# A change to a kernel

A Trainium2 kernel in raw Bass. Each change is traced through the code before it is run; then its result is given, and at the end why.

## The inputs

From the reference program:

~~~python
D_MODEL = 2048
BATCH = 1
SEQ = 256
DEPTH = 2
HEAD_DIM = 128
N_MIX_HEADS = D_MODEL // HEAD_DIM
A_HEADS = 3 * N_MIX_HEADS // 4
A_WIDTH = A_HEADS * HEAD_DIM
B_GROUPS = N_MIX_HEADS - A_HEADS
B_GROUP_DIM = HEAD_DIM
B_WIDTH = B_GROUPS * B_GROUP_DIM
EVEN_IN_WIDTH = 3 * A_WIDTH + B_WIDTH
DILATED_CONFIGS = ((128, 1), (512, 4), (2048, 16))
C_HEADS = D_MODEL // (2 * HEAD_DIM)
C_QK_WIDTH = C_HEADS * 2 * HEAD_DIM
C_V_DIM = 2 * HEAD_DIM
ODD_IN_WIDTH = 2 * C_QK_WIDTH + C_HEADS * C_V_DIM
D_FF = 4 * D_MODEL
NUM_BUCKETS = 32
MAX_DISTANCE = 1024
BIAS_HEADS = A_HEADS + C_HEADS
Q_BLOCK = 128
NORM_EPS = 1e-6
NEG_INF = -1e30
N_EVEN = (DEPTH + 1) // 2
N_ODD = DEPTH // 2
kernel_name = "hybrid_dilated_fourier_diffattn_encoder"
_drawn_inputs = setup_inputs
def setup_inputs(seed: int = 0) -> dict:
    key = jax.random.key(seed)
    ks = jax.random.split(key, 20)
    f32 = jnp.float32
    nrm = lambda k, shape, s: jax.random.normal(k, shape, f32) * s
    return {
        'x': nrm(ks[0], (BATCH, SEQ, D_MODEL), 1.0),
        'norm_mix_g': 1.0 + nrm(ks[1], (DEPTH, D_MODEL), 0.02),
        'norm_ffn_g': 1.0 + nrm(ks[2], (DEPTH, D_MODEL), 0.02),
        'norm_final_g': 1.0 + nrm(ks[3], (D_MODEL,), 0.02),
        'rel_bias_table': nrm(ks[4], (NUM_BUCKETS, BIAS_HEADS), 0.3),
        'w_in_even': nrm(ks[5], (N_EVEN, D_MODEL, EVEN_IN_WIDTH), D_MODEL ** -0.5),
        'w_fnet': nrm(ks[6], (N_EVEN, B_GROUPS, B_GROUP_DIM, B_GROUP_DIM), B_GROUP_DIM ** -0.5),
        'w_out_even': nrm(ks[7], (N_EVEN, D_MODEL, D_MODEL), D_MODEL ** -0.5),
        'w_qkv_odd': nrm(ks[8], (N_ODD, D_MODEL, ODD_IN_WIDTH), D_MODEL ** -0.5),
        'lambda_q1': nrm(ks[9], (N_ODD, HEAD_DIM), 0.1),
        'lambda_k1': nrm(ks[10], (N_ODD, HEAD_DIM), 0.1),
        'lambda_q2': nrm(ks[11], (N_ODD, HEAD_DIM), 0.1),
        'lambda_k2': nrm(ks[12], (N_ODD, HEAD_DIM), 0.1),
        'subln_g': 1.0 + nrm(ks[13], (N_ODD, C_V_DIM), 0.02),
        'w_out_odd': nrm(ks[14], (N_ODD, D_MODEL, D_MODEL), D_MODEL ** -0.5),
        'w_ff1': nrm(ks[15], (DEPTH, D_MODEL, D_FF), D_MODEL ** -0.5),
        'w_ff2': nrm(ks[16], (DEPTH, D_FF, D_MODEL), 0.5 * D_FF ** -0.5),
    }
def setup_inputs(seed=0):
    import zlib
    import numpy as np
    out = dict(_drawn_inputs(seed))
    spreads = {}
    factors = {'norm_mix_g': 3.287,
     'norm_ffn_g': 3.589,
     'norm_final_g': 8.68,
     'lambda_q1': 3.092,
     'subln_g': 35.814,
     'lambda_q2': 3.531}
    for name, (base, spread) in spreads.items():
        noise = np.random.default_rng([zlib.crc32(name.encode()), seed]).standard_normal(out[name].shape)
        drawn = base * np.exp(spread * noise) if base else spread * noise
        out[name] = __import__('jax').numpy.asarray(drawn.astype(out[name].dtype))
    for name, factor in factors.items():
        out[name] = (out[name] * factor).astype(out[name].dtype)
    return out
~~~

## The kernel

This version passes the check below. Parts that the changes do not touch are left out, as marked.

~~~python
from contextlib import ExitStack
import math
import numpy as np
import concourse.bass as bass
from concourse import mybir
F32 = mybir.dt.float32
F32R = mybir.dt.float32r
ALU = mybir.AluOpType
ACT = mybir.ActivationFunctionType
AX_X = mybir.AxisListType.X
P = 128
D = 2048
SEQ = 256
KT = D // P
QT = SEQ // P
A_HEADS, GROUPS, C_HEADS = 12, 4, 8
HEADS = A_HEADS + C_HEADS
BUCKETS = 32
FF_CHUNKS = 4
EPS = 1e-6
SCALE = 1.0 / math.sqrt(P)
# ... lines 22 to 29 left out
COL_GROUPS = D // WIDE
# ... lines 31 to 34 left out
CHUNK_OF = {lo: c for c, (lo, hi) in enumerate(CHUNKS)}
WARM = 9
# ... lines 37 to 43 stand in the diff
    return U_QKV1 + 4 + 6 * min(h, LEAN1) + 4 * max(h - LEAN1, 0)
U_OUT0 = OPEN + 3 * A_HEADS
U_FF0 = U_OUT0 + KT
U_QKV1 = U_FF0 + 2 * KT * FF_CHUNKS
U_OUT1 = U_QKV1 + 6 * C_HEADS
U_FF1 = U_OUT1 + KT
UNITS = U_FF1 + 2 * KT * FF_CHUNKS
MIX_HEAD0 = A_HEADS - GROUPS
W_FF0 = 2 * A_HEADS + GROUPS
# ... lines 53 to 66 left out
G_OUT1 = G_FF0 + COL_GROUPS * FF_CHUNKS
G_FF1 = G_OUT1 + COL_GROUPS
G_LAST = G_FF1 + COL_GROUPS * (FF_CHUNKS - 1)
# ... lines 70 to 83 left out
def trunk(nc, first_x, x_fm, x_tok, opening, weights, final_gain, subln, lambdas, positions, w_fnet,
          channel_dft, position_dft, identity, out):
    ctx = ExitStack()
    with ctx:
# ... lines 88 to 123 left out
        ident = sb("ident", [P, P])
# ... lines 125 to 139 left out
        probs = logits
# ... lines 141 to 152 left out
        row_inv = sb("row_inv", [P, 2, QT])
        lam_inv = sb("lam_inv", [P, QT])
        part0, o_norm = pos_dft[:, 0, :, :], pos_dft[:, 1, :, :]
        attn = sb("attn", [P, QT, SEQ])
        attn_t = sb("attn_t", [P, 2, QT, SEQ], F32R)
# ... lines 158 to 163 stand in the diff
        o_sum, o_mean, o_inv = (o_stats[:, i, :] for i in range(3))
        acc = [pb(f"acc{i}", [P, 2 * SEQ]) for i in range(2)]
# ... lines 166 to 178 left out
        attn_store = nc.dram_tensor("attn_store", (P, 2 * SEQ), F32, kind="Internal").ap()
# ... lines 180 to 205 left out
        pt_ready, pt_copied, pt_split = sem("pt_ready"), sem("pt_copied"), sem("pt_split")
        attn_blocked, attn_stored, attn_turned = sem("attn_blocked"), sem("attn_stored"), sem("attn_turned")
# ... lines 208 to 225 left out
        def load_bias(eng, landed, line_head, first, last):
            for t in range(QT):
                src = bass.AP(bias_line.tensor, line_head * LINE + P * t, [[1, P], [LINE, last - first], [1, SEQ]])
                eng.dma_start(bias[:, first:last, t, :], src).then_inc(landed, 16)
        def store_rows(eng, t, lo, hi):
            eng.dma_start(out.rearrange("(t p) d -> p t d", p=P)[:, t, lo:hi], y[:, t, lo:hi]).then_inc(y_stored, 16)
# ... lines 232 to 242 stand in the diff
            return source.rearrange("p t (a j c) -> p t a j c", a=QT, j=QUADS)
        def turned_tile(flat, j):
            return flat.rearrange("p (i t a r) -> p a t i r", i=QUADS, t=QT, a=QT)[:, j, :, :, :]
        def turned_rows(flat, kt):
            return turned_tile(flat, kt)[:, ::-1, ::-1, ::-1]
        def token_blocks(tile):
            return tile.rearrange("p (t i r) -> p t i r", t=QT, i=QUADS)
        def out_of(h, j):
            return turned_tile(turned_out, j) if h < VECTOR1 else attn_flat[:, j * SEQ:(j + 1) * SEQ]
        def head_out(tile, h):
            return token_blocks(tile) if h < VECTOR1 else tile
# ... lines 254 to 289 left out
        def _(pool):
# ... lines 291 to 294 left out
            pool.dma_start(ident[:], identity).then_inc(small_landed, 16)
# ... lines 296 to 310 left out
            def exchange_attn(n):
                k = vector_turns(n)
# ... lines 313 to 319 stand in the diff
                spread_quadrants(attn_store, turned_attn, attn_turned)
            def exchange_output(h):
# ... lines 322 to 328 left out
                spread_quadrants(out_store, turned_out, out_turned)
            def output_inverse(h):
# ... lines 331 to 336 stand in the diff
                if h < VECTOR1:
                    exchange_attn(A_HEADS + h)
                output_inverse(h)
                if h < VECTOR1:
# ... lines 341 to 349 left out
        def _(act):
# ... lines 351 to 364 left out
            def narrow(u, w, o=0, ow=0, before=(), first=(), second=()):
                for step in before:
                    step()
                split_hi(2 * u + 4, o)
                for step in first:
                    step()
                copy_cross(u, w, o, ow)
                split_hi(2 * u + 5, o)
                for step in second:
                    step()
            def quarter(u, o=0, before=(), first=(), second=(), split=True):
                for step in before:
                    step()
                if split:
                    split_hi(2 * u + 4, o)
                for step in first:
                    step()
                if split:
                    split_hi(2 * u + 5, o)
                for step in second:
                    step()
# ... lines 386 to 404 left out
            def values_hi(layer, group, count):
# ... lines 406 to 417 left out
            def exps(m, s, heads_before):
                def step():
                    act.wait_ge(neg_ready, s + 1)
                    act.wait_ge(attn_ready, QT * heads_before)
                    for t in range(QT):
                        act.activation(probs[:, m, t, :], logits[:, m, t, :], ACT.Exp, bias=neg_max[:, m, t:t + 1],
                                       accum_out=row_sum[:, m, t:t + 1]).then_inc(exp_done, 1)
                return step
            def copy_attn(n):
                def step():
                    act.wait_ge(o_ready, n)
                    if by_vector(n):
                        act.wait_ge(attn_turned, 16 * QUADS * (vector_turns(n) + 1))
                        for kt in range(QT):
                            ins = act.activation(token_blocks(attn_t[:, 0, kt, :]), turned_rows(turned_attn, kt), ACT.Copy)
                        ins.then_inc(pt_copied, 1)
                    else:
                        act.wait_ge(pt_ready, tensor_turns(n) + 1)
                        act.activation(attn_t[:, 0, :, :], ps_attn_t[:, :, ::-1], ACT.Copy).then_inc(pt_copied, 1)
                return step
# ... lines 438 to 476 left out
            def copy_maps():
                act.wait_ge(map_ready, 1)
                act.activation(ch_map[:, :, 0, :], ps_o[:].rearrange("p (g e) -> p g e", g=GROUPS), ACT.Copy)
                act.activation(ch_map[:, :, 1, :], attn_flat.rearrange("p (g e) -> p g e", g=GROUPS), ACT.Copy
# ... lines 481 to 484 left out
            def hi_att0(h):
                def step():
                    act.wait_ge(o_ready, h + 1)
                    act.activation(mid[:, h, 0:SEQ], ps_o[:, 0:SEQ], ACT.Copy).then_inc(mid_hi, 1)
                return step
            def copy_mixed(g):
                def step():
                    act.wait_ge(mix1_ready, g + 1)
                    act.wait_ge(mix2_ready, g)
                    act.activation(mixed[:, 0, :], ps_scores[1][:, 0, :], ACT.Copy).then_inc(mix_copied, 1)
                return step
            def hi_mix(g):
                def step():
                    act.wait_ge(mix2_ready, g + 1)
                    act.activation(mid[:, A_HEADS + g, 0:SEQ], ps_aux[:, 0:SEQ], ACT.Copy).then_inc(mid_hi, 1)
                return step
            for h in range(A_HEADS):
                u, w, g = head0_unit(h), head0_narrow(h), h - MIX_HEAD0
                if h == 0:
                    narrow(u, w, before=[values_hi(0, 0, 0)])
# ... lines 505 to 513 stand in the diff
                    last = h % V_HEADS0 == V_HEADS0 - 1
                    group = h // V_HEADS0 + 1
                    quarter(u + 2, first=[exps(0, h, h)],
                            second=([copy_maps, exp_lambdas] if h == 0 else []) +
                            ([values_hi(0, group, group)] if last else []))
            def wide_stage(u0, g0, n, last=()):
                for g in range(COL_GROUPS):
                    for q in range(4):
                        u = u0 + 4 * g + q
                        if g == 0:
                            quarter(u, **last[q])
                        elif q == 0:
                            quarter(u, first=[squares(n, g0 + g - 1, g - 1)])
                        elif q == 1:
                            quarter(u, first=[turned_hi(n, g - 1)])
                        else:
# ... lines 530 to 536 stand in the diff
                def step():
                    act.wait_ge(inv_ready, (N_FFN0, N_FFN1)[J >= UP_GROUPS] + 1)
                    act.wait_ge(hidden_turned, QUADS * J + QUADS * oJ)
# ... lines 540 to 557 left out
            def up_group(J, u, g, m, n, o=0, oJ=0, om=0):
                start = [squares(n, groups_before(n) - 1, COL_GROUPS - 1)] if n is not None else []
                before = [turned_hi(n, COL_GROUPS - 1)] if n is not None else []
                if g:
                    before = [hi_hidden(J - 1, g - 1, oJ)]
# ... lines 563 to 573 left out
            def o_squares(h):
                def step():
                    act.wait_ge(o_ready, A_HEADS + h + 1)
                    if h:
                        act.wait_ge(osq_done, QT * h)
                    else:
                        act.wait_ge(sq_done, SQUARES * (N_MIX1 + 1))
                    for t in range(QT):
                        act.activation(o_sq[:, t, :], ps_o[:, t * SEQ:(t + 1) * SEQ], ACT.Square,
                                       accum_out=o_sum[:, t:t + 1]).then_inc(osq_done, 1)
                return step
            def hi_att1(h):
                def step():
                    if h < VECTOR1:
                        act.wait_ge(out_turned, 16 * QUADS * (h + 1))
                    else:
                        act.wait_ge(ot_ready, h - VECTOR1 + 1)
                    for j in range(2):
                        act.activation(head_out(mid[:, 2 * h + j, 0:SEQ], h), out_of(h, j), ACT.Copy,
                                       scale=sub_gain[:, j:j + 1]).then_inc(mid_hi, 1)
                return step
# ... lines 595 to 597 left out
            quarter(U_QKV1 + 3, second=[values_hi(1, 0, 3)])
            for h in range(C_HEADS):
                u, w, n, s = head1_unit(h), head1_narrow(h), A_HEADS + h, A_HEADS + 2 * h
                lean_before = h - 1 >= LEAN1
                last_values = [values_hi(1, VALUES_LAST, 3 + VALUES_LAST)] if h == LEAN1 else []
                if h == 0:
                    narrow(u, w)
# ... lines 605 to 627 stand in the diff
                        dict(before=[o_squares(end)], first=[hi_att1(end)]), none))
            feed_forward(act, 1, up_group, down_group)
            for g in range(COL_GROUPS):
                for q in range(4):
# ... lines 632 to 634 left out
                    elif g and q == 0:
                        first = [squares(N_FINAL, G_LAST + g - 1, g - 1)]
                    quarter(u, first=first, split=u + 2 < UNITS)
            last = COL_GROUPS - 1
            for t, rows in enumerate(Y_ACT):
                act.wait_ge(x_done, QT * (G_LAST + last) + t + 1)
                square_tokens(SQUARES * N_FINAL + QT * last + t, t, last)
                act.wait_ge(inv_ready, N_FINAL + t + 1)
                act.wait_ge(y_gained, QT * last)
# ... lines 644 to 648 left out
        def _(dve):
# ... lines 650 to 654 left out
            def narrow(u, w, evac, o=0, before=(), first=(), second=()):
                for step in before:
                    step()
                split_lo(2 * u + 4, o)
                for step in first:
                    step()
                evac()
                split_lo(2 * u + 5, o)
                for step in second:
                    step()
            def quarter(u, o=0, before=(), first=(), second=(), split=True):
                for step in before:
                    step()
                if split:
                    split_lo(2 * u + 4, o)
                for step in first:
                    step()
                if split:
                    split_lo(2 * u + 5, o)
                for step in second:
                    step()
# ... lines 676 to 694 left out
            def fourier_part(w, g):
                def step():
# ... lines 697 to 699 left out
                    dve.scalar_tensor_tensor(u_t, summed, 1.0, rstd[:], ALU.mult, ALU.mult).then_inc(scaled, 1)
# ... lines 701 to 707 left out
            def lo_gx(n, k, source, hi_to):
                dve.wait_ge(gx_hi, KT * n + hi_to + 1)
                dve.scalar_tensor_tensor(gx[:, k, SEQ:], source, gain[:, n, bass.ts(k, 1)],
                                         gx[:, k, 0:SEQ].bitcast(F32), ALU.mult, ALU.subtract).then_inc(gx_ready, 1)
# ... lines 712 to 717 left out
            def turn_x(n, group, g, i):
                def step():
# ... lines 720 to 722 left out
                    elif n == N_FFN0:
                        dve.wait_ge(mix1_ready, GROUPS)
# ... lines 725 to 758 left out
            def values_lo(layer, group, count):
                def step():
                    for t in range(QT):
                        v = v_of(group)
                        dve.wait_ge(v_hi_ready, QT * count + t + 1)
                        dve.scalar_tensor_tensor(v[:, 1, t, :], v_banks[layer][t], rstd_col[:, t:t + 1],
                                                 v[:, 0, t, :].bitcast(F32), ALU.mult, ALU.subtract
                                                 ).then_inc(v_split, 1)
                return step
            def score_rows(m, s, exps_before, head):
                def step():
# ... lines 770 to 775 stand in the diff
                    dve.tensor_reduce(row_max[:, m, :], logits[:, m, :, :], AX_X, ALU.max).then_inc(max_done, 1)
                    dve.wait_ge(max_done, s + 1)
                    dve.tensor_scalar(neg_max[:, m, :], row_max[:, m, :], -1.0, None, ALU.mult
                                      ).then_inc(neg_ready, 1)
                return step
            def lo_attn(n):
                def step():
                    dve.wait_ge(pt_copied, n + 1)
                    if by_vector(n):
                        for kt in range(QT):
                            ins = dve.tensor_tensor(token_blocks(attn_t[:, 1, kt, :]), turned_rows(turned_attn, kt),
                                                    token_blocks(attn_t[:, 0, kt, :].bitcast(F32)), ALU.subtract)
                        ins.then_inc(pt_split, 1)
                    else:
                        dve.tensor_tensor(attn_t[:, 1, :, :], ps_attn_t[:, :, ::-1], attn_t[:, 0, :, :].bitcast(F32),
                                          ALU.subtract).then_inc(pt_split, 1)
                return step
# ... lines 793 to 797 left out
            dve.tensor_scalar(gx[:, 0, 0:SEQ], summed, gain[:, N_MIX0, 0:1], None, ALU.mult).then_inc(gx_hi, 1)
# ... lines 799 to 803 left out
            dve.tensor_tensor(lam_prod[:], lam_in[:, 0:4:2], lam_in[:, 1:4:2], ALU.mult).then_inc(lam_steps, 1)
            dve.tensor_scalar(sub_gain[:], sub_gain_in[:], 1.0 - LAMBDA_INIT, None, ALU.mult).then_inc(lam_steps, 1)
# ... lines 806 to 825 left out
            def normalise(h):
                def step():
                    dve.wait_ge(exp_done, QT * (h + 1))
                    if h:
# ... lines 830 to 839 stand in the diff
                def step():
                    k = vector_turns(n)
# ... lines 842 to 848 stand in the diff
                def step():
                    dve.wait_ge(mid_hi, MADE0[tile] + 1)
# ... lines 851 to 853 left out
            def lo_att0(h):
                return lo_part(h, ps_o[:, 0:SEQ])
            def lo_mix(g):
                return lo_part(A_HEADS + g, ps_aux[:, 0:SEQ])
# ... lines 858 to 862 left out
            for h in range(A_HEADS):
# ... lines 864 to 866 left out
                to_q, to_k = heads_part(w, q, 2 * h, SCALE), heads_part(w + 1, k, 2 * h + 1)
                if h == 0:
                    narrow(u, w, to_q, before=[values_lo(0, 0, 0)], first=[token_rstd(N_MIX0)])
# ... lines 870 to 881 stand in the diff
                    last = h % V_HEADS0 == V_HEADS0 - 1
                    group = h // V_HEADS0 + 1
                    quarter(u + 2, first=softmax, second=[values_lo(0, group, group)] if last else [])
            def wide_stage(u0, g0, n, banks, last):
                for g in range(COL_GROUPS):
                    for q in range(4):
                        u, group = u0 + 4 * g + q, g0 + g
                        if g == 0 and q < 3:
                            quarter(u, **last[q])
                        elif q == 3:
                            quarter(u, first=[add_group(u, group, g, banks), turn_x(n, group, g, 0)],
                                    second=[turn_x(n, group, g, 1)])
                        elif q == 0:
                            quarter(u, first=[turn_x(n, group - 1, g - 1, 2)], second=[turn_x(n, group - 1, g - 1, 3)])
                        elif q == 1:
# ... lines 897 to 899 left out
            def norm_end(n):
                group, g = groups_before(n) - 1, COL_GROUPS - 1
                return (dict(first=[token_stats(n), turn_x(n, group, g, 2)], second=[turn_x(n, group, g, 3)]),
# ... lines 903 to 909 stand in the diff
                    dve.wait_ge(squared, QT * (J + 1) + QT * oJ)
                    if J % UP_GROUPS:
# ... lines 912 to 927 left out
            def hidden_end(J, g, m, oJ=0, om=0):
                return (dict(first=[turn_hidden(J, m, 2, oJ, om)], second=[turn_hidden(J, m, 3, oJ, om)]),
                        dict(first=[lo_hidden(g, m, om)]))
            def up_group(J, u, g, m, n, o=0, oJ=0, om=0):
# ... lines 932 to 934 left out
                elif n is not None:
# ... lines 936 to 950 left out
            def combine(h):
                def step():
# ... lines 953 to 955 left out
                    dve.reciprocal(row_inv[:], row_sum[:]).then_inc(soft_steps, 1)
# ... lines 957 to 963 left out
                    if h and by_vector(A_HEADS + h - 1):
                        dve.wait_ge(attn_blocked, vector_turns(A_HEADS + h))
                    else:
                        dve.wait_ge(pt_ready, tensor_turns(A_HEADS + h))
                    for t in range(QT):
                        dve.scalar_tensor_tensor(attn[:, t, :], probs[:, 1, t, :], lam_inv[:, t:t + 1],
                                                 part0[:, t, :], ALU.mult, ALU.add).then_inc(attn_ready, 1)
                return step
            def head_norm(h):
                def step():
# ... lines 974 to 979 left out
                    elif h:
                        dve.wait_ge(ot_ready, h - VECTOR1)
                    for t in range(QT):
                        dve.tensor_scalar(o_norm[:, t, :], ps_o[:, t * SEQ:(t + 1) * SEQ], o_inv[:, t:t + 1], None,
                                          ALU.mult).then_inc(onorm_ready, 1)
                return step
            def lo_att1(h):
                def step():
                    dve.wait_ge(mid_hi, MID_ATT1 + 2 * (h + 1))
                    for j in range(2):
                        lo, hi = head_out(mid[:, 2 * h + j, SEQ:], h), head_out(mid[:, 2 * h + j, 0:SEQ], h).bitcast(F32)
                        source = out_of(h, j)
                        for part in range(QT) if h < VECTOR1 else (slice(0, SEQ),):
                            ins = dve.scalar_tensor_tensor(lo[:, part], source[:, part], sub_gain[:, j:j + 1], hi[:, part],
                                                           ALU.mult, ALU.subtract)
                        ins.then_inc(mid_ready, 1)
                return step
            def turn_output(h):
                def step():
                    dve.wait_ge(onorm_ready, QT * (h + 1))
                    if h:
                        dve.wait_ge(out_stored, 16 * h)
                    dve.transpose(blocks_out(out_blocks), blocks_in(o_norm)).then_inc(out_blocked, 1)
                return step
            def scores1(m, h):
                return score_rows(m, A_HEADS + 2 * h + m, QT * A_HEADS + 4 * h, h)
# ... lines 1006 to 1009 left out
            quarter(U_QKV1 + 3, second=[values_lo(1, 0, 3)])
            dve.wait_ge(bias_second, 16 * QT)
            dve.wait_ge(lam_steps, 4)
            for h in range(C_HEADS):
                u, w, n = head1_unit(h), head1_narrow(h), 2 * A_HEADS + 4 * h
                lean_before = h - 1 >= LEAN1
                to_qa, to_ka = heads_part(w, q, n, SCALE), heads_part(w + 1, k, n + 1)
                to_qb, to_kb = heads_part(w + 2, q, n + 2, SCALE), heads_part(w + 3, k, n + 3)
                last_values = [values_lo(1, VALUES_LAST, 3 + VALUES_LAST)] if h == LEAN1 else []
                if h == 0:
                    narrow(u, w, to_qa, first=[token_rstd(N_MIX1)])
# ... lines 1021 to 1044 stand in the diff
                        dict(before=[head_norm(end)], first=[lo_att1(end)])))
            dve.wait_ge(qk_ready, 2 * A_HEADS + 4 * C_HEADS)
            feed_forward(dve, 1, up_group, down_group)
            end = hidden_end(2 * UP_GROUPS - 1, COL_GROUPS - 1, MID_FF1 + KT * FF_CHUNKS - TILES)
            def gained(t, g):
                dve.wait_ge(x_done, QT * (G_LAST + g) + t + 1)
                dve.tensor_tensor(y[:, t, columns(g)], x[:, t, columns(g)], gain_row[:, columns(g)], ALU.mult
# ... lines 1052 to 1058 left out
            for g in range(COL_GROUPS):
                for part in range(4):
# ... lines 1061 to 1063 left out
                    elif u < UNITS - 2:
                        quarter(u, first=[add_group(u, G_LAST + g, g, ffn_banks)] if part == 3 else [],
                                second=[gain_group(g - 1)] if g and part == 0 else [])
            last = COL_GROUPS - 1
            for t in range(QT):
                dve.wait_ge(*((first_rows_done, G_LAST + COL_GROUPS), (last_rows_done, 1))[t])
                dve.tensor_tensor(x[:, t, columns(last)], x[:, t, columns(last)], ffn_banks[last][t], ALU.add
                                  ).then_inc(x_done, 1)
                gained(t, last)
                dve.wait_ge(sq_done, SQUARES * N_FINAL + QT * last + t + 1)
# ... lines 1074 to 1076 left out
                dve.wait_ge(y_gained, QT * last + t + 1)
# ... lines 1078 to 1082 left out
        def _(pe):
            def narrow_half(n, w, kts, o=0, hooks=None):
                hooks = hooks or {}
# ... lines 1086 to 1099 left out
            def narrow(u, w, o=0, ow=0, hooks=({}, {})):
                if w > 1:
                    pe.wait_ge(acc_free, w - 1 + ow)
                narrow_half(2 * u, w, FIRST, o, hooks[0])
                narrow_half(2 * u + 1, w, SECOND, o, hooks[1])
# ... lines 1105 to 1122 left out
            def quarter(u, q, operand, banks, done, o=0, free=(), tiles=None, middle=(), late=(), after=(),
                        order=range(KT)):
                for part in range(2):
                    if tiles is not None:
                        ready, count = tiles
                        pe.wait_ge(ready, count + 4 * q + 2 * part + 2)
                    wide_half(2 * u + part, part, q, operand, banks, o, free if part == q == 0 else (),
                              late if part else (), done if part == 1 and q == 3 else None, order)
                    for step in after if part else middle:
                        step()
# ... lines 1133 to 1143 left out
            def spread(n):
                def step():
                    pe.wait_ge(inv_ready, n + 1)
                    for t in range(QT):
                        ins = pe.matmul(spread_bank[(N_MIX0, N_MIX1).index(n)][:, t * P:(t + 1) * P],
                                        rstd_col[:, t:t + 1].to_broadcast([P, P]), ident[:], start=True, stop=True)
# ... lines 1150 to 1155 left out
            def scores(m, qk, read):
                def step():
                    pe.wait_ge(qk_ready, qk)
                    if read:
                        pe.wait_ge(scores_read, read)
                    for t in range(QT):
                        ins = split_matmul(ps_scores[m][:, t, :], lambda a: q_t[:, a, t * P:(t + 1) * P],
                                           lambda b: k_t[:, b, :], True, True)
                    ins.then_inc(scores_ready, 1)
                return step
            def turn_attn(n):
                def step():
                    pe.wait_ge(attn_ready, QT * (n + 1))
                    if n == 0:
# ... lines 1170 to 1181 stand in the diff
                def step():
                    group, part = h // V_HEADS0, h % V_HEADS0
# ... lines 1184 to 1188 left out
                    for kt in range(QT):
                        ins = split_matmul(ps_o[:, 0:SEQ], lambda a: v[:, a, kt, part * P:(part + 1) * P],
                                           lambda b: attn_t[:, b, kt, :], kt == 0, kt == QT - 1)
                    ins.then_inc(o_ready, 1)
                return step
            def mix_channels(g):
# ... lines 1195 to 1205 left out
            def mix_positions(g):
# ... lines 1207 to 1238 left out
            for kt in range(KT):
                w, w_rest = hi_open[:, kt % OPEN_RING, :], lo_open[:, kt % OPEN_RING, :]
                hi, lo = ([gx[:, kt, a * SEQ + t * P:a * SEQ + (t + 1) * P] for t in range(QT)] for a in range(2))
                pe.wait_ge(gx_hi, kt + 1)
                pe.wait_ge(open_hi, kt + 1)
                for t in range(QT):
                    pe.matmul(v_banks[0][t], hi[t], w, start=kt == 0, stop=False)
                pe.wait_ge(gx_ready, kt + 1)
                for t in range(QT):
                    pe.matmul(v_banks[0][t], lo[t], w, start=False, stop=False)
                pe.wait_ge(open_lo, kt + 1)
                for t in range(QT):
                    ins = pe.matmul(v_banks[0][t], hi[t], w_rest, start=False, stop=kt == KT - 1)
                    if t == 0 and kt == KT - 1:
                        ins.then_inc(v_first_done, 1)
                ins.then_inc(open_used, 1)
                if kt == 1:
                    bias_rows()
            pe.wait_ge(small_landed, 16 * 3)
            for h in range(A_HEADS):
                u, w, g = head0_unit(h), head0_narrow(h), h - MIX_HEAD0
                if h == 0:
                    narrow(u, w, hooks=({}, {4: [token_sums]}))
# ... lines 1262 to 1278 stand in the diff
                    for q in range(4):
                        u, tiles = u0 + 4 * g + q, (mid_ready, m) if g == 0 else None
                        extra = hooks[q] if g == 0 else none
# ... lines 1282 to 1294 left out
            wide_stage(U_OUT0, G_OUT0, out_banks,
                       ((bank_read(v_split, QT * A_HEADS // V_HEADS0), narrow_free(W_FF0 - 1)),
                        (bank_read(scores_read, A_HEADS), bank_read(mix_copied, GROUPS)),
                        both(QT * (G_OUT0 + 1)), both(QT * (G_OUT0 + 2))),
                       MID_ATT0, (dict(late=[mix_channels(GROUPS - 1), turn_attn(A_HEADS - 1)], after=[mix_positions(GROUPS - 1)]),
                                  dict(middle=[attend0(A_HEADS - 1)]), none, none), ORDER0)
# ... lines 1301 to 1325 left out
            def attend1(h):
# ... lines 1327 to 1339 left out
            def turn_output(h):
                def step():
                    pe.wait_ge(onorm_ready, QT * (h + 1))
                    for j in range(2):
                        for t in range(QT):
                            ins = pe.transpose(attn_flat[:, j * SEQ + t * P:j * SEQ + (t + 1) * P],
                                               o_norm[:, t, j * P:(j + 1) * P], ident[:])
                    ins.then_inc(ot_ready, 1)
                return step
            def scores1(m, h):
                return scores(m, 2 * A_HEADS + 4 * h + 2 * m + 2, A_HEADS + 2 * h)
            def values1(group, u, q, **hooks):
                values_quarter(1, group, 3 + group if group else 0, u, q, **hooks)
# ... lines 1353 to 1358 left out
            values1(0, U_QKV1 + 2, 2, tiles=tiles, after=[spread(N_MIX1)])
            values1(0, U_QKV1 + 3, 3, tiles=tiles)
            for h in range(C_HEADS):
                u, w = head1_unit(h), head1_narrow(h)
                lean_before = h - 1 >= LEAN1
                if h == 0:
                    narrow(u, w)
# ... lines 1366 to 1372 stand in the diff
                if lean_before:
# ... lines 1374 to 1380 stand in the diff
                    values1(group_v, u + 4, part, middle=[scores1(1, h)])
                    values1(group_v, u + 5, part + 1)
            end = C_HEADS - 1
            wide_stage(U_OUT1, G_OUT1, out_banks,
# ... lines 1385 to 1387 left out
                       MID_ATT1, (dict(middle=[scores1(1, end)]),
                                  dict(late=[turn_attn(HEADS - 1)], after=[attend1(end)]),
                                  dict(after=[turn_output(end)]), none))
            feed_forward(pe, 1, up_group, down_group)
            wide_stage(UNITS - KT, G_LAST, ffn_banks, last_free(G_LAST), MID_FF1 + KT * (FF_CHUNKS - 1))
# ... lines 1393 to 1405 left out
def feed_forward(eng, layer, up_group, down_group):
    u0, g0 = (U_FF0, U_FF1)[layer], (G_FF0, G_FF1)[layer]
    m0, j0 = (MID_FF0, MID_FF1)[layer], layer * UP_GROUPS
    def up(chunk, c=0):
        u, m, J = u0 + 2 * KT * chunk, m0 + KT * chunk, j0 + COL_GROUPS * chunk
        n = (N_FFN0, N_FFN1)[layer]
        for g in range(COL_GROUPS):
            up_group(J + g, u + 4 * g, g, m + TILES * g, n if chunk == g == 0 else None,
                     2 * KT * c, COL_GROUPS * c, KT * c)
    def down(chunk, c=0):
        u, m = u0 + 2 * KT * chunk + KT, m0 + KT * (chunk + 1) - TILES
        G, J = g0 + COL_GROUPS * chunk, j0 + COL_GROUPS * (chunk + 1) - 1
        for g in range(COL_GROUPS):
# ... lines 1419 to 1427 stand in the diff
        return list(w.reshape(KT, P, w.shape[1] // P, P).transpose(2, 1, 0, 3).reshape(-1, P, KT * P))
    def group(w, col, order=range(KT)):
# ... lines 1430 to 1433 left out
    def mlp(w1, w2):
        parts = []
        for c in range(FF_CHUNKS):
# ... lines 1437 to 1448 left out
    for h in range(C_HEADS):
        units += [t[2 * h], t[n + 2 * h], t[2 * h + 1], t[n + 2 * h + 1]]
        if h < LEAN1:
# ... lines 1452 to 1476 left out
    return onehot, a_head_row, channel, position, np.eye(P, dtype=np.float32)
# ... lines 1478 to 1507 left out
~~~

## The check

Each version is built for the chip and then run in the instruction-level simulator with its race detector on. The run must end, and the outputs must be finite and agree with the reference within bounds. A version can fail by a data race, a semaphore race, a deadlock, NaN or inf, wrong values, a read of memory that it has not written, or a refusal by the build. The simulator fills memory that was never written with NaN and refuses most reads of bytes that still belong to an earlier tile.

## Change 1, to the kernel above

~~~diff
--- before.py
+++ after.py
@@ -37,7 +37,7 @@
 V_HEADS0, V_HEADS1 = 4, 2
 LEAN1 = C_HEADS - V_HEADS1
 VALUES_LAST = C_HEADS // V_HEADS1 - 1
-VECTOR1 = LEAN1
+VECTOR0, VECTOR1 = A_HEADS - 2, LEAN1
 def head0_unit(h):
     return OPEN + 3 * h
 def head1_unit(h):
@@ -158,6 +158,7 @@
         hidden_tok = bias[:, C_HEADS:C_HEADS + 2, :, :].rearrange("p a t k -> p a (t k)")
         hidden_blocks = hidden_tok.rearrange("p t (k j c) -> p t k j c", j=QUADS, c=QUAD)
         turned_attn = sb("turned_attn", [P, 2 * SEQ])
+        attn_blocks0 = attn[:].rearrange("p t k -> p (t k)")
         attn_blocks1, out_blocks, turned_out = (bias[:, C_HEADS + i, :, :].rearrange("p t k -> p (t k)") for i in range(3))
         o_sq = mixed
         o_stats = sb("o_stats", [P, 3, QT])
@@ -232,11 +233,13 @@
         def columns(g):
             return slice(g * WIDE, (g + 1) * WIDE)
         def by_vector(n):
-            return A_HEADS <= n < A_HEADS + VECTOR1
+            return 0 < n <= VECTOR0 or A_HEADS <= n < A_HEADS + VECTOR1
         def vector_turns(n):
-            return min(max(n - A_HEADS, 0), VECTOR1)
+            return min(max(n - 1, 0), VECTOR0) + min(max(n - A_HEADS, 0), VECTOR1)
         def tensor_turns(n):
             return n - vector_turns(n)
+        def attn_of(n):
+            return probs[:, 0, :, :] if n < A_HEADS else attn[:]
         def blocks_out(flat):
             return flat.rearrange("p (j t a r) -> p t a j r", j=QUADS, t=QT, a=QT)
         def blocks_in(source):
@@ -313,7 +316,7 @@
                 pool.wait_ge(attn_blocked, k + 1)
                 if k:
                     pool.wait_ge(attn_turned, 16 * QUADS * k)
-                pool.dma_start(attn_store, attn_blocks1).then_inc(attn_stored, 16)
+                pool.dma_start(attn_store, attn_blocks0 if n < A_HEADS else attn_blocks1).then_inc(attn_stored, 16)
                 pool.wait_ge(attn_stored, 16 * (k + 1))
                 if n:
                     pool.wait_ge(pt_split, n)
@@ -331,6 +334,8 @@
                 pool.wait_ge(omean_ready, h + 1)
                 pool.tensor_tensor(o_inv, o_mean, minus_half[:], ALU.pow).then_inc(oinv_ready, 1)
             token_inverse(N_MIX0)
+            for n in range(1, VECTOR0 + 1):
+                exchange_attn(n)
             token_inverse(N_FFN0)
             token_inverse(N_MIX1)
             for h in range(C_HEADS):
@@ -505,9 +510,8 @@
                     narrow(u + 1, w + 1)
                 else:
                     mixing = g > 0
-                    narrow(u, w, first=[copy_mixed(g - 1)] if mixing else [],
-                           second=[copy_attn(h - 1)] + ([hi_mix(g - 1)] if mixing else []))
-                    narrow(u + 1, w + 1, second=[hi_att0(h - 1)])
+                    narrow(u, w, second=([hi_att0(h - 2)] if h > 1 else []) + ([copy_mixed(g - 1)] if mixing else []))
+                    narrow(u + 1, w + 1, second=([hi_mix(g - 1)] if mixing else []) + [copy_attn(h - 1)])
                 if g >= 0:
                     narrow(u + 2, w + 2, first=[exps(0, h, h)])
                 else:
@@ -530,7 +534,8 @@
                             quarter(u)
             none = dict()
             wide_stage(U_OUT0, G_OUT0, N_FFN0,
-                       (dict(first=[copy_mixed(GROUPS - 1), copy_attn(A_HEADS - 1)], second=[hi_mix(GROUPS - 1)]),
+                       (dict(first=[hi_att0(A_HEADS - 2), copy_mixed(GROUPS - 1), copy_attn(A_HEADS - 1)],
+                             second=[hi_mix(GROUPS - 1)]),
                         dict(first=[hi_att0(A_HEADS - 1)]), none, none))
             load_bias(act, bias_second, A_HEADS, 0, C_HEADS)
             def rectify(J, u, oJ, o):
@@ -605,23 +610,26 @@
                     narrow(u + 1, w + 1)
                     narrow(u + 2, w + 2, first=[exps(0, s, n)])
                 elif not lean_before:
-                    narrow(u, w, second=[copy_attn(n - 1)])
-                    narrow(u + 1, w + 1)
-                    narrow(u + 2, w + 2, before=[o_squares(h - 1)], first=[exps(0, s, n)], second=last_values)
+                    narrow(u, w)
+                    narrow(u + 1, w + 1, first=[copy_attn(n - 1)])
+                    narrow(u + 2, w + 2, first=[exps(0, s, n)])
                 else:
-                    narrow(u, w, first=[exps(1, s - 1, n - 1)], second=[hi_att1(VECTOR1 - 1)])
+                    narrow(u, w, first=[exps(1, s - 1, n - 1)])
                     narrow(u + 1, w + 1, second=[copy_attn(n - 1)])
                     narrow(u + 2, w + 2, first=[exps(0, s, n)])
                 if lean_before:
-                    narrow(u + 3, w + 3, before=[o_squares(h - 1)], second=[hi_att1(h - 1)])
+                    narrow(u + 3, w + 3, before=[o_squares(h - 1)], second=[hi_att1(h - 2), hi_att1(h - 1)])
+                elif h:
+                    narrow(u + 3, w + 3, before=[o_squares(h - 1)], second=last_values)
                 else:
                     narrow(u + 3, w + 3)
                 if h < LEAN1:
                     last = h % V_HEADS1 == V_HEADS1 - 1
                     group_v = h // V_HEADS1 + 1
-                    quarter(u + 4, first=[exps(1, s + 1, n)], second=[hi_att1(h - 1)] if h else [])
+                    quarter(u + 4, first=[exps(1, s + 1, n)])
                     now = last and h < LEAN1 - 1
-                    quarter(u + 5, second=[values_hi(1, group_v, 3 + group_v)] if now else [])
+                    quarter(u + 5, second=([hi_att1(h - 1)] if h else []) +
+                            ([values_hi(1, group_v, 3 + group_v)] if now else []))
             end = C_HEADS - 1
             wide_stage(U_OUT1, G_OUT1, N_FFN1,
                        (dict(first=[exps(1, A_HEADS + 2 * end + 1, HEADS - 1)]), dict(first=[copy_attn(HEADS - 1)]),
@@ -770,6 +778,11 @@
                     dve.wait_ge(scores_ready, s + 1)
                     if exps_before:
                         dve.wait_ge(exp_done, exps_before)
+                    if 0 < s < A_HEADS:
+                        if by_vector(s - 1):
+                            dve.wait_ge(attn_blocked, vector_turns(s))
+                        else:
+                            dve.wait_ge(pt_ready, tensor_turns(s))
                     dve.tensor_tensor(logits[:, m, :, :], ps_scores[m][:], bias[:, head, :, :], ALU.add
                                       ).then_inc(scores_read, 1)
                     dve.wait_ge(scores_read, s + 1)
@@ -830,10 +843,8 @@
                         dve.wait_ge(attn_ready, QT * h)
                     dve.reciprocal(row_inv[:, 0, :], row_sum[:, 0, :]).then_inc(soft_steps, 1)
                     dve.wait_ge(soft_steps, h + 1)
-                    if h:
-                        dve.wait_ge(pt_ready, h)
                     for t in range(QT):
-                        dve.tensor_scalar(attn[:, t, :], probs[:, 0, t, :], row_inv[:, 0, t:t + 1], None, ALU.mult
+                        dve.tensor_scalar(probs[:, 0, t, :], probs[:, 0, t, :], row_inv[:, 0, t:t + 1], None, ALU.mult
                                           ).then_inc(attn_ready, 1)
                 return step
             def turn_attn(n):
@@ -842,7 +853,7 @@
                     dve.wait_ge(attn_ready, QT * (n + 1))
                     if k:
                         dve.wait_ge(attn_stored, 16 * k)
-                    dve.transpose(blocks_out(attn_blocks1), blocks_in(attn[:])
+                    dve.transpose(blocks_out(attn_blocks0 if n < A_HEADS else attn_blocks1), blocks_in(attn_of(n))
                                   ).then_inc(attn_blocked, 1)
                 return step
             def lo_part(tile, source):
@@ -870,12 +881,12 @@
                     narrow(u + 1, w + 1, to_k)
                     dve.wait_ge(bias_first, 16 * QT)
                 else:
-                    narrow(u, w, to_q, second=[lo_attn(h - 1)] + ([lo_mix(g - 1)] if g > 0 else []) +
+                    narrow(u, w, to_q, second=([lo_att0(h - 2)] if h > 1 else []) +
                            ([negative_lambda] if h == 1 else []))
-                    narrow(u + 1, w + 1, to_k, second=[lo_att0(h - 1)])
+                    narrow(u + 1, w + 1, to_k, second=([lo_mix(g - 1)] if g > 0 else []) + [lo_attn(h - 1)])
                 if h == BIAS_FIRST:
                     dve.wait_ge(bias_rest, 16 * QT)
-                softmax = [score_rows(0, h, QT * h, h), normalise(h)]
+                softmax = [score_rows(0, h, QT * h, h), normalise(h)] + ([turn_attn(h)] if by_vector(h) else [])
                 if g >= 0:
                     narrow(u + 2, w + 2, fourier_part(w + 2, g), first=softmax)
                 else:
@@ -903,7 +914,7 @@
                         dict(first=[turned_lo(n, g)]))
             none = dict()
             wide_stage(U_OUT0, G_OUT0, N_FFN0, out_banks,
-                       (dict(first=[lo_attn(A_HEADS - 1)], second=[lo_mix(GROUPS - 1)]),
+                       (dict(first=[lo_att0(A_HEADS - 2), lo_attn(A_HEADS - 1)], second=[lo_mix(GROUPS - 1)]),
                         dict(first=[lo_att0(A_HEADS - 1)]), none))
             def turn_hidden(J, m, i, oJ=0, om=0):
                 def step():
@@ -1021,24 +1032,25 @@
                     narrow(u + 1, w + 1, to_ka)
                     narrow(u + 2, w + 2, to_qb, first=[scores1(0, h)])
                 elif not lean_before:
-                    narrow(u, w, to_qa, second=[lo_attn(A_HEADS + h - 1)])
-                    narrow(u + 1, w + 1, to_ka)
-                    narrow(u + 2, w + 2, to_qb, before=[head_norm(h - 1)], first=[scores1(0, h)],
-                           second=[turn_output(h - 1)] + last_values)
+                    narrow(u, w, to_qa)
+                    narrow(u + 1, w + 1, to_ka, first=[lo_attn(A_HEADS + h - 1)])
+                    narrow(u + 2, w + 2, to_qb, first=[scores1(0, h)])
                 else:
-                    narrow(u, w, to_qa, first=[scores1(1, h - 1), combine(h - 1)], second=[lo_att1(VECTOR1 - 1)])
+                    narrow(u, w, to_qa, first=[scores1(1, h - 1), combine(h - 1)])
                     narrow(u + 1, w + 1, to_ka, second=[lo_attn(A_HEADS + h - 1)])
                     narrow(u + 2, w + 2, to_qb, first=[scores1(0, h)])
                 if lean_before:
-                    narrow(u + 3, w + 3, to_kb, before=[head_norm(h - 1)], second=[lo_att1(h - 1)])
+                    narrow(u + 3, w + 3, to_kb, before=[head_norm(h - 1)], second=[lo_att1(h - 2), lo_att1(h - 1)])
+                elif h:
+                    narrow(u + 3, w + 3, to_kb, before=[head_norm(h - 1)], second=[turn_output(h - 1)] + last_values)
                 else:
                     narrow(u + 3, w + 3, to_kb)
                 if h < LEAN1:
                     last = h % V_HEADS1 == V_HEADS1 - 1
                     group_v = h // V_HEADS1 + 1
-                    quarter(u + 4, first=[scores1(1, h), combine(h), turn_attn(A_HEADS + h)],
-                            second=[lo_att1(h - 1)] if h else [])
-                    quarter(u + 5, second=[values_lo(1, group_v, 3 + group_v)] if last and h < LEAN1 - 1 else [])
+                    quarter(u + 4, first=[scores1(1, h), combine(h), turn_attn(A_HEADS + h)])
+                    quarter(u + 5, second=([lo_att1(h - 1)] if h else []) +
+                            ([values_lo(1, group_v, 3 + group_v)] if last and h < LEAN1 - 1 else []))
             end = C_HEADS - 1
             wide_stage(U_OUT1, G_OUT1, N_FFN1, out_banks,
                        (dict(first=[scores1(1, end), combine(end)]), dict(before=[lo_attn(HEADS - 1)]),
@@ -1170,12 +1182,12 @@
                         pe.wait_ge(map_copied, 1)
                     elif n <= A_HEADS:
                         pe.wait_ge(pt_split, n)
-                    else:
+                    elif n > A_HEADS + VECTOR1:
                         pe.wait_ge(mid_ready, MID_ATT1 + 2 * (n - A_HEADS))
                     for kt in range(QT):
                         for t in range(QT):
                             ins = pe.transpose(ps_attn_t[:, kt, t * P:(t + 1) * P],
-                                               attn[:, t, kt * P:(kt + 1) * P], ident[:])
+                                               attn_of(n)[:, t, kt * P:(kt + 1) * P], ident[:])
                     ins.then_inc(pt_ready, 1)
                 return step
             def attend0(h):
@@ -1262,17 +1274,21 @@
                     narrow(u + 1, w + 1, hooks=({4: [spread(N_MIX0)]}, {4: [group_maps]}))
                     pe.wait_ge(line_copied, 1)
                 elif g > 0:
-                    narrow(u, w, hooks=({}, {4: [mix_channels(g - 1), turn_attn(h - 1)], 8: [mix_positions(g - 1)]}))
-                    narrow(u + 1, w + 1, hooks=({}, {4: [attend0(h - 1)]}))
+                    narrow(u, w, hooks=({}, {8: [mix_channels(g - 1)]}))
+                    narrow(u + 1, w + 1, hooks=({8: [mix_positions(g - 1)]}, {}))
+                elif h == 1:
+                    narrow(u, w, hooks=({}, {4: [turn_attn(0)]}))
+                    narrow(u + 1, w + 1)
                 else:
-                    narrow(u, w, hooks=({}, {4: [turn_attn(h - 1)]}))
-                    narrow(u + 1, w + 1, hooks=({}, {4: [attend0(h - 1)]}))
+                    narrow(u, w)
+                    narrow(u + 1, w + 1)
+                attend = [attend0(h - 1)] if h else []
                 if g >= 0:
-                    narrow(u + 2, w + 2, hooks=({8: [scores(0, 2 * h + 2, h)]}, {}))
+                    narrow(u + 2, w + 2, hooks=({8: [scores(0, 2 * h + 2, h)]}, {8: attend}))
                 else:
                     group = h // V_HEADS0 + 1
                     values_quarter(0, group, group, u + 2, h % V_HEADS0,
-                                   middle=[scores(0, 2 * h + 2, h)] + ([lambda_sums] if h == 0 else []))
+                                   middle=[scores(0, 2 * h + 2, h)] + ([lambda_sums] if h == 0 else []), after=attend)
             none = dict()
             def wide_stage(u0, g0, banks, free, m, hooks=(none,) * 4, order=range(KT)):
                 for g in range(COL_GROUPS):
@@ -1366,7 +1382,7 @@
                     narrow(u + 1, w + 1)
                 elif not lean_before:
                     narrow(u, w)
-                    narrow(u + 1, w + 1, hooks=({}, {8: [attend1(h - 1)]}))
+                    narrow(u + 1, w + 1)
                 else:
                     narrow(u, w, hooks=({8: [scores1(1, h - 1)]}, {}))
                     narrow(u + 1, w + 1, hooks=({}, {4: [turn_attn(A_HEADS + h - 1)]}))
@@ -1374,7 +1390,7 @@
                     narrow(u + 2, w + 2, hooks=({8: [scores1(0, h)]}, {8: [attend1(h - 1)]}))
                     narrow(u + 3, w + 3, hooks=({}, {8: [turn_output(h - 1)]}))
                 else:
-                    narrow(u + 2, w + 2, hooks=({8: [scores1(0, h)]}, {}))
+                    narrow(u + 2, w + 2, hooks=({8: [scores1(0, h)]}, {8: [attend1(h - 1)] if h else []}))
                     narrow(u + 3, w + 3)
                 if h < LEAN1:
                     group_v, part = h // V_HEADS1 + 1, 2 * (h % V_HEADS1)
@@ -1419,9 +1435,9 @@
             down_group(u + 4 * g, G + g, g, J, m, 2 * KT * c, COL_GROUPS * c, KT * c)
     up(0)
     down(0)
-    with eng.Fori(0, FF_CHUNKS - 2) as c:
-        up(1, c)
-        down(1, c)
+    for chunk in range(1, FF_CHUNKS - 1):
+        up(chunk)
+        down(chunk)
     up(FF_CHUNKS - 1)
 def weight_units(w_in, w_out0, ff1, ff2, w_qkv, w_out1):
     def tiles(w):
~~~

### Trace

**Step 1. The diff, in order.**
- `VECTOR0 = 10` is added. `attn_blocks0` is a flat view of `attn`. `by_vector` is now true for n=1..10 and 12..17. `vector_turns`, `tensor_turns` and `attn_of` change or appear.
- Pool: the source of the store into `attn_store` depends on n, and exchanges 1..10 are added.
- ACT: `hi_att0`, `hi_mix`, `copy_attn`, `o_squares`, `hi_att1` and `last_values` move between units; `copy_mixed` moves within its unit.
- DVE: `score_rows` gains a wait, `normalise` works in place on `probs[:,0]` and loses `pt_ready`, `turn_attn` runs in layer 0, and the `lo_*` steps move.
- PE: one wait of `turn_attn` is narrowed. The mix and attend hooks move; the turn hooks of n=1..10 are dropped.
- `feed_forward`: `Fori` becomes a Python loop.

**Step 2. Counters by hand.** `vector_turns`: n=1→0, 2→1, 10→9, 11→10, 12→10, 13→11, 18→16, 19→16. `tensor_turns`: 0→0, 1→1, 2→1, 11→1, 12→2, 18→2, 19→3. PE turns n=0, 11, 18, 19, so `pt_ready` reaches 4. DVE turns the other 16. The counts match their producers.

**Step 3. Is `probs[:,0]` overwritten while it is being turned?** Head 1: `score_rows` has s=1 and `by_vector(0)` is false, so it waits for `pt_ready` 1, given by PE `turn_attn(0)` in unit u of head 1. PE reaches that before the scores of u+2. Head 2: `attn_blocked` 1. Head 11: `attn_blocked` 10. Each covers the previous reader. At s=12 no wait applies, and the last reader of the layer 0 probabilities is PE turn 11. DVE has already run `lo_attn(11)`, which waits for `pt_copied` 12; ACT gave that after `pt_ready` 2. ACT's `exps` waits for `neg_ready`, which follows the same DVE wait. The omission at s=12 is harmless.

**Step 4. `attn` as transpose target.** Its layer 0 writer is now `dve.transpose(blocks_out(attn_blocks0 ...), blocks_in(attn_of(n)))`. At n=1, k=0, no stored wait applies and no printed earlier reader exists. At n=2 it waits for `attn_stored` 16, so the store of n=1 has finished. At n=10 it waits for 144. The source is complete through `attn_ready` 2(n+1), which also covers the same-engine read after write. Both operands are fp32 SBUF with the shapes of layer 1.

In layer 1, `combine(0)` overwrites `attn` after `pt_ready` 2. Does that cover the store of n=10? Pool waits for `attn_stored` 160 before spreading, ACT `copy_attn(10)` waits for `attn_turned` 640, and DVE `lo_attn(10)` waits for `pt_copied` 11. The chain orders it. `combine(1)` waits for `attn_blocked` 11, `combine(6)` for 16 and `combine(7)` for `pt_ready` 3. Each names the previous turn.

**Step 5. Pool.** Exchange n waits for `attn_blocked` k+1, then `attn_turned` 64k (DRAM reuse), stores, waits for the full `attn_stored` 16(k+1), then `pt_split` n before overwriting `turned_attn`. For n=1, `lo_attn(0)` gives `pt_split` 1 in head 1, u+1; DVE blocks attn 1 later in u+2. For n=10, `lo_attn(9)` is in head 10. Does the queue order stall something? `token_inverse(N_FFN0)` follows exchange 10, which only needs head 10, and the stats come later. In layer 1, exchange_attn(12+h) needs head h u+4; the inverse and `exchange_output(h)` need head h+1 u+3; exchange 13+h needs head h+1 u+4. The order agrees with DVE's. The Trainium skill's DMA page says only the full semaphore increment means landed data; each wait here is for full multiples.

**Step 6. `MADE0` was not altered, while tile steps moved: do the `mid_hi` numbers still fit?** Old order: att 0..7, mix 0, att 8, mix 1, att 9, mix 2, att 10, mix 3, att 11. New: head 2 makes att 0, head 8 att 6, head 9 att 7 then mix 0, head 10 att 8 then mix 1, head 11 att 9 then mix 2, then the wide stage makes att 10, mix 3, att 11. The sequence is the same, on ACT and DVE alike, so `dve.wait_ge(mid_hi, MADE0[tile] + 1)` and `ORDER0` still hold.

**Step 7. Cycles in a layer 0 head, middle trip h=9.** PE u: `mix_channels(0)`; ACT u second: `hi_att0(7)` needs `o_ready` 8, given in head 8; then `copy_mixed(0)`. PE u+1: `mix_positions(0)`. ACT u+1: `hi_mix(0)`, then `copy_attn(8)` needs `o_ready` 8 and `attn_turned` for turn 8, both from head 8. DVE u+1: `lo_attn(8)`. PE u+2: scores 9, then `attend0(8)`. No backward edge appears. The bodies of the mix and attend steps are partly left out; their inputs are all produced earlier in this order. At h=1 `attend0(0)` follows `lo_attn(0)`; head 0 has an empty list. In the wide stage `attend0(10)` already ran in head 11, `hi_att0(10)` precedes `copy_attn(11)`, and PE's first quarter needs `mid_ready` only 4 above base, with 13 made. `attn_t` reuse is held by `o_ready` n.

**Step 8. Value slots.** Group 2 is evacuated at head 7; attends 0..3 finished by head 4. In layer 1 group 2 is evacuated at head 3 after attend 1 in head 2; group 3 at head 6 u+3, before attend 6 in head 7. Later attends do not reach a reused pair, assuming the unprinted `v_of` alternates.

**Step 9. The narrowed wait in PE `turn_attn`.** At n=18 no `mid_ready` wait remains. Is `ps_attn_t` still being read? Its prior attention readers were `copy_attn(11)` and `lo_attn(11)`; heads 0..5 of layer 1 use `turned_out` and `turned_attn` in SBUF. `attend1` and intervening waits put those reads far behind, and `attn_ready` 38 follows them on DVE. Keeping the old wait would want `hi_att1(5)`, now in head 7 u+3. At n=19 the wait is base+14: att 0..6 give exactly 14 in head 7 u+3. This closes.

**Step 10. Layer 1 order.** Head h: `copy_attn`/`lo_attn` at u+1, `attend1(h-1)` at u+2, `o_squares`/`head_norm` at u+3, `turn_output` at u+3 second, `hi_att1(h-1)` at u+5. Head 6 has no u+5, so att 5 is made in head 7 before att 6: none skipped, none doubled. `turned_out` is not exchanged again after h=5. PE `turn_output(6)` comes after `attend1(6)`, past the reads of turn 18.

**Step 11. The unrolled loop.** Chunks 1 and 2 were `up(1, c)` with c=0,1; now `up(1)`, `up(2)` give u, J and m by the same strides, with offsets 0 as chunks 0 and 3 already use. `n` stays None. The totals agree.

**Step 12. Forecast.** No fault follows from the printed lines. The riskiest access is the rewrite of `probs[:, 0]` by the next head, closed by `dve.wait_ge(attn_blocked, vector_turns(s))` and its `pt_ready` twin. Residual risk lies in unprinted waits in `attend0`, `attend1` and `mix_positions`. A pass is expected.

Verdict before the run: it passes the check (chance of passing: 82 in 100).

### Result

The version passed the check. It also gave the right result on a Trainium2 chip.

## Why change 1 passed

A near version deadlocked:

~~~text
DeadlockException: Deadlock detected!
simulate(): machine quiescent with 32 timeline(s) still parked — deadlock:
  core 0 I-14897: parked on SemWait { wait: SyncWait { sync_type: semaphore, id: 142, ant_name: Some("mid_ready"), wait_mode: sem_ge_imm, wait_value: Some(92), wait_reg: None }, receive_overhead_ns: 29 }
  core 0 I-18911: parked on SemWait { wait: SyncWait { sync_type: semaphore, id: 132, ant_name: Some("lo_ready"), wait_mode: sem_ge_reg, wait_value: None, wait_reg: Some("SP_tmp_104") }, receive_overhead_ns: 0 }
[cut]
~~~

From that version to this one:

~~~diff
--- before.py
+++ after.py
@@ -1183,5 +1183,5 @@
                     elif n <= A_HEADS:
                         pe.wait_ge(pt_split, n)
-                    else:
+                    elif n > A_HEADS + VECTOR1:
                         pe.wait_ge(mid_ready, MID_ATT1 + 2 * (n - A_HEADS))
                     for kt in range(QT):
~~~

The easiest place to break is PE `turn_attn(18)`, hooked in unit u+1 of head 7. The change moves `lo_att1(5)` to unit u+3 of that head, as `second=[lo_att1(h - 2), lo_att1(h - 1)]`. The near version's plain `else:` still made turn 18 wait for `mid_ready` at `MID_ATT1 + 2 * (n - A_HEADS)`, that is base + 12. Only att 0..4, base + 10, exist by then.

DVE has to pass `lo_attn(18)` before it reaches u+3. That waits for `pt_copied`, from ACT `copy_attn(18)`, which waits for `pt_ready` from this same PE turn. The cycle closes.

The message's `mid_ready` wait of 92 fits n=18: 92 - 12 = 80, one tile count of 16 + 64 before layer 1. It is likely this PE wait. The `lo_ready` wait, through an SP register, is likely weight streaming stalled behind it.

`elif n > A_HEADS + VECTOR1:` excludes 18 and keeps 19, whose base + 14 is met by att 0..6. Dropping the wait is sound because outputs 0..5 are read from `turned_out`, not from `attn_flat`. Of the outputs made before turn 19, only that of `turn_output(6)` goes to `attn_flat` in PSUM, and turn 19 still waits for its readers. The rule comes from the code: a wait's count must be produced before any step that depends on the waiter.

The trace in hindsight. The forecast was right. Step 9 decided it: turn 18 has no `mid_ready` wait, the old one "would want `hi_att1(5)`, now in head 7 u+3", and turn 19's base + 14 is met. It stopped before writing out the cycle through `pt_ready`, `pt_copied` and `lo_attn(18)`, and step 12 named the `probs[:, 0]` rewrite as riskiest instead. The recounts hold: 16 vector and 4 tensor turns, 160 and 640 for turn 10, 13 tiles made. Step 8 assumed that `v_of` alternates, but it gives `v_second` only for group 1, so in layer 1 groups 2 and 3 both use `v_tok`, and attend 5 in head 6 u+2 comes before group 3 at u+3; steps 7 and 12 left waits in the attend and mix bodies open. The simulator pass settles those for the checker, and the chip run gave the right result.

To carry over. When a change moves the step that increments a semaphore later in an engine's order, recount each wait on it by another engine, and check that the producer does not itself depend on that waiter. Before accepting a dropped wait, find which buffer's readers it protected and whether they still use that buffer.
